# A change to a kernel

A Trainium2 kernel in Tile. Each change is traced through the code before it is run; then its result is given, and at the end why.

## The inputs

From the reference program:

~~~python
D_MODEL = 2048
BATCH = 1
SEQ = 256
DEPTH = 1
HEAD_DIM = 64
N_Q_HEADS = 16
N_KV_HEADS = 2
GQA_GROUP = N_Q_HEADS // N_KV_HEADS
ATTN_WIDTH = N_Q_HEADS * HEAD_DIM
KV_WIDTH = N_KV_HEADS * HEAD_DIM
WINDOW = 128
BLOCK = 128
MIX_WIDTH = D_MODEL
CONV_WIDTH = MIX_WIDTH - ATTN_WIDTH
CONV_GROUP_SIZE = 64
N_CONV_GROUPS = CONV_WIDTH // CONV_GROUP_SIZE
CONV_KERNEL = 31
IN_WIDTH = ATTN_WIDTH + 2 * KV_WIDTH + 2 * CONV_WIDTH
D_FF = 5632
LN_EPS = 1e-5
DEEPNORM_ALPHA = (2.0 * DEPTH) ** 0.25
DEEPNORM_BETA = (8.0 * DEPTH) ** -0.25
ATTN_SCALE = 1.0 / math.sqrt(HEAD_DIM)
kernel_name = "hymba_swa_sink_conformer_conv_macaron_deepnorm"
_drawn_inputs = setup_inputs
def setup_inputs(seed: int = 0) -> dict:
    key = jax.random.key(seed)
    ks = jax.random.split(key, 24)
    L = DEPTH
    nrm = lambda k, shape, s: jax.random.normal(k, shape, jnp.float32) * s
    gain = lambda k, n: 1.0 + nrm(k, (L, n), 0.02)
    return {
        "x": nrm(ks[0], (BATCH, SEQ, D_MODEL), 1.0),
        "ffn1_w_gate": nrm(ks[1], (L, D_MODEL, D_FF), D_MODEL ** -0.5),
        "ffn1_w_up": nrm(ks[2], (L, D_MODEL, D_FF), D_MODEL ** -0.5),
        "ffn1_w_down": nrm(ks[3], (L, D_FF, D_MODEL), D_FF ** -0.5 * DEEPNORM_BETA),
        "ln1_g": gain(ks[4], D_MODEL),
        "ln1_b": nrm(ks[5], (L, D_MODEL), 0.02),
        "w_in": nrm(ks[6], (L, D_MODEL, IN_WIDTH), D_MODEL ** -0.5),
        "b_in": nrm(ks[7], (L, IN_WIDTH), 0.02),
        "attn_sinks": nrm(ks[8], (L, N_Q_HEADS), 0.5),
        "conv_dw_w": nrm(ks[9], (L, CONV_KERNEL, CONV_WIDTH), CONV_KERNEL ** -0.5),
        "conv_dw_b": nrm(ks[10], (L, CONV_WIDTH), 0.02),
        "conv_ln_g": gain(ks[11], CONV_WIDTH),
        "conv_ln_b": nrm(ks[12], (L, CONV_WIDTH), 0.02),
        "w_out": nrm(ks[13], (L, MIX_WIDTH, D_MODEL), MIX_WIDTH ** -0.5 * DEEPNORM_BETA),
        "b_out": nrm(ks[14], (L, D_MODEL), 0.02),
        "ln2_g": gain(ks[15], D_MODEL),
        "ln2_b": nrm(ks[16], (L, D_MODEL), 0.02),
        "ffn2_w_gate": nrm(ks[17], (L, D_MODEL, D_FF), D_MODEL ** -0.5),
        "ffn2_w_up": nrm(ks[18], (L, D_MODEL, D_FF), D_MODEL ** -0.5),
        "ffn2_w_down": nrm(ks[19], (L, D_FF, D_MODEL), D_FF ** -0.5 * DEEPNORM_BETA),
        "ln3_g": gain(ks[20], D_MODEL),
        "ln3_b": nrm(ks[21], (L, D_MODEL), 0.02),
    }
def setup_inputs(seed=0):
    import zlib
    import numpy as np
    out = dict(_drawn_inputs(seed))
    spreads = {}
    factors = {'ln1_g': 2.81,
     'b_in': 6.866,
     'attn_sinks': 48.72,
     'conv_dw_b': 6.252,
     'conv_ln_g': 102.507,
     'conv_ln_b': 102.192,
     'b_out': 29.601,
     'ln2_g': 2.712,
     'ln2_b': 2.874,
     'ln3_g': 23.669,
     'ln3_b': 22.844,
     'ln1_b': 5.714}
    for name, (base, spread) in spreads.items():
        noise = np.random.default_rng([zlib.crc32(name.encode()), seed]).standard_normal(out[name].shape)
        drawn = base * np.exp(spread * noise) if base else spread * noise
        out[name] = __import__('jax').numpy.asarray(drawn.astype(out[name].dtype))
    for name, factor in factors.items():
        out[name] = (out[name] * factor).astype(out[name].dtype)
    return out
~~~

## The kernel

This version passes the check below. Parts that the changes do not touch are left out, as marked.

~~~python
import math
from contextlib import ExitStack
import concourse.bass as bass
import concourse.tile as tile
from concourse import mybir
from concourse._compat import with_exitstack
from concourse.masks import make_identity
F32 = mybir.dt.float32
F32R = mybir.dt.float32r
BF16 = mybir.dt.bfloat16
I32 = mybir.dt.int32
AF = mybir.ActivationFunctionType
ALU = mybir.AluOpType
AX = mybir.AxisListType
PSUM = bass.MemoryType.PSUM
P = 128
D = 2048
S = 256
DFF = 5632
KT = D // P
JT = DFF // P
JA = 24
JG = 2
NC_ = D // 512
HD = 64
NT = 8
CK = 31
ALPHA = 2.0 ** 0.25
SCALE = 1.0 / math.sqrt(HD)
EPS = 1e-5
NEG = -1e30
RSQRT_SEED = float(0x5F3759DF)
RAW_BUFS = 4
RING = 8
LEAD = 7
SKEW = 6
BEHIND = 7
LAST = 8
BC = 6
ORDER = "ccqqccqqccqqcc"
CAP = 1.6
FILL = 4.0
CONV_AT = (1, 3, 1)
HB = 5
TURNS = 4
WARM = 15
POOL_FIRST = (2, 3)
POOL_SPLITS = range(8, 76)
ZB = 5
LN_AT = (
# ... lines 51 to 53 left out
ATT = ((1, 1, 3, 3, 6, 8, 9), (1, 2, 4, 4, 6, 8, 9))
ENGINES = {getattr(mybir.EngineType, e) for e in ("PE", "DVE", "Activation", "Pool", "SP")}
class Steps:
    def __init__(self, nc, pool, sources, head, pooled, xT, x_raw, xcat):
        self.nc, self.pool, self.sources, self.head, self.pooled = nc, pool, sources, head, pooled
        self.xT, self.x_raw, self.xcat = xT, x_raw, xcat
        self.loaded = self.open = self.whole = self.done = self.used = self.now = 0
        self.jobs, self.ready = [], {}
        self.later, self.background, self.backlog = [], None, 0.0
        self.most = len(sources)
        n = KT // 2
        self.order = [g * n + t for t in range(TURNS) for g in range(2)]
        self.order += [g * n + t for g in range(2) for t in range(TURNS, n)]
    def get_x(self, k0, nk):
        k = slice(k0, k0 + nk)
        src = self.xT[k0 // 2].rearrange("p (k n) -> p k n", k=2)
        self.nc.sync.dma_start(self.x_raw[:, k], src)
        self.jobs.append((None, self.x_raw[:, k], self.xcat[:, k]))
    def get(self, raw, n, at, width):
        src = self.sources[n][:, at : at + width] if n >= 4 else self.head[n, at // 512]
        self.nc.sync.dma_start(raw[:, at : at + width], src)
        self.jobs.append((n, raw[:, at : at + width], at))
    def raw(self):
        n = self.loaded
        self.loaded += 1
        self.open += 1
        return self.pool.tile([P, 1024], F32, tag="raw", name=f"raw{n}", bufs=RAW_BUFS)
# ... lines 81 to 96 left out
    def split(self):
        nc = self.nc
        n, raw, at = self.jobs.pop(0)
        if n is None:
            nc.scalar.copy(at[:, :, 0, :], raw)
            nc.vector.tensor_tensor(out=at[:, :, 1, :], in0=raw, in1=at[:, :, 0, :].bitcast(F32), op=ALU.subtract)
        else:
            if n not in self.ready:
                self.ready[n] = [
                    self.pool.tile([P, 1024], F32R, tag=t, name=f"{t}{n}", bufs=RING) for t in ("hi", "lo")
                ]
            cols = slice(at, at + raw.shape[1])
            hi, lo = (t[:, cols] for t in self.ready[n])
            nc.scalar.copy(hi, raw)
            eng = nc.gpsimd if n in self.pooled else nc.vector
            eng.tensor_tensor(out=lo, in0=raw, in1=hi.bitcast(F32), op=ALU.subtract)
            if eng is nc.vector:
                self.vector(1.16, 1.3)
            if cols.stop == 1024:
                self.whole = n + 1
        while self.jobs and self.jobs[0][0] == "free":
            self.jobs.pop(0)
            self.open -= 1
            self.load()
    def ahead(self, most):
        while most > 0 and self.jobs:
            n = self.jobs[0][0]
            if n is not None and n >= min(self.used + LEAD, self.done + RING, self.most):
                break
            self.split()
            most -= 1
    def take(self):
        n = self.used
        self.used += 1
        while n >= self.whole:
            self.split()
        return self.ready.pop(n)
    def release(self):
        self.done += 1
    def until(self, n=None):
        self.most = len(self.sources) if n is None else self.used + n
    def at(self, delay, work, after=False):
        self.later.append((self.now + delay, after, work))
    def vector(self, us, ready=0.0):
        self.backlog = max(self.backlog, ready) + us
    def tensor(self, us):
        self.backlog = max(0.0, self.backlog - us)
    def tick(self, us):
        self.tensor(us)
        if self.background is not None:
            self.background()
    def step(self, us=2.6):
        self.now += 1
        self.tensor(us)
        for after in (False, True):
            due = [x for x in self.later if x[0] <= self.now and x[1] == after]
            self.later = [x for x in self.later if not (x[0] <= self.now and x[1] == after)]
            for x in due:
                x[2]()
            if not after:
                self.ahead(2)
        if self.background is not None:
            self.background()
@with_exitstack
def hybrid_layer(
    ctx: ExitStack, tc: tile.TileContext, xT, head, x, wu1, wd1, win, wout, wu2, wd2,
    rows, ln_cols, b_in, b_tok, sinks, cw, cpar, out,
):
    nc = tc.nc
    const = ctx.enter_context(tc.tile_pool(name="const", bufs=1))
    small = ctx.enter_context(tc.tile_pool(name="small", bufs=4))
    wpool = ctx.enter_context(tc.tile_pool(name="wpool", bufs=1))
    act = ctx.enter_context(tc.tile_pool(name="act", bufs=1))
    psA = ctx.enter_context(tc.tile_pool(name="psA", bufs=2, space=PSUM))
    psB, psC = (ctx.enter_context(tc.tile_pool(name=n, bufs=2, space=PSUM)) for n in ("psB", "psC"))
    xcat = act.tile([P, KT, 2, S], F32R, tag="xcat", name="xcat0")
    sources = []
    def add_ffn(wu, wd):
        for j0, j1 in ((0, JA), (JA, JT)):
            for g in range(j0 // JG, j1 // JG):
                sources.extend(wu[g, q, h] for q in range(4) for h in range(2))
            for c in range(NC_):
                sources.extend(wd[c, g, h] for g in range(j0 // 4, j1 // 4) for h in range(2))
    add_ffn(wu1, wd1)
    first = len(sources)
    sources.extend(win[i, h] for i in range(26) for h in range(2))
    for half in (0, 1):
        for c in range(NC_):
            sources.extend(wout[c, 2 * half + g, h] for g in range(2) for h in range(2))
    second = len(sources)
    add_ffn(wu2, wd2)
    pooled = {first + i for i in POOL_SPLITS}
    for n in (first, second):
        pooled |= {n + i for i in POOL_FIRST}
    pooled.add(second + BEHIND - 1)
    xt = act.tile([P, 2, D], F32, tag="xt", name="xt")
    st = Steps(nc, wpool, sources, head, pooled, xT, xt.rearrange("p b (k n) -> p (b k) n", n=S), xcat)
    st.load()
    ones = act.tile([P, 1024], BF16, tag="z", name="ones", bufs=ZB)
    nc.vector.memset(ones[:, :256], 1.0)
    idle = psA.tile([P, 2, 512], F32, tag="gu", name="idle")
    for _ in range(WARM):
        nc.tensor.matmul(idle[:, 0, :256], ones[:, :P], ones[:, :256], start=True, stop=True)
    ident = const.tile([P, P], F32, name="ident")
    make_identity(nc, ident)
    mask = const.tile([P, 3 * P], BF16, name="mask")
    nc.gpsimd.memset(mask, 0.0)
    for lo_, base, mult, step in ((0, 0, 1, -1), (P, -1, -1, 1), (2 * P, 0, 1, -1)):
        nc.gpsimd.affine_select(
            out=mask[:, lo_ : lo_ + P], in_=mask[:, lo_ : lo_ + P], compare_op=ALU.is_ge,
            fill=NEG, base=base, pattern=[[step, P]], channel_multiplier=mult,
        )
    bias = const.tile([P, 26], F32, name="bias")
    cw_sb = const.tile([P, NT, CK], F32, name="cw_sb")
    cp_sb = const.tile([P, 3, NT], F32, name="cp_sb")
    psink = const.tile([P, NT, 2, 2], F32, name="psink")
    nsink = const.tile([P, NT, 2, 2], F32, name="nsink")
    def load_constants():
        nc.sync.dma_start(bias, b_in)
        nc.sync.dma_start(cw_sb, cw)
        nc.sync.dma_start(cp_sb, cpar)
        nc.sync.dma_start(
            psink, sinks.rearrange("t b h -> (t b h)").partition_broadcast(P).rearrange("p (t b h) -> p t b h", t=NT, b=2)
        )
        nc.gpsimd.tensor_scalar(out=nsink, in0=psink, scalar1=-1.0, scalar2=None, op0=ALU.mult)
        nc.gpsimd.tensor_scalar(out=bias[:, 18:], in0=bias[:, 18:], scalar1=0.5, scalar2=None, op0=ALU.mult)
        nc.gpsimd.tensor_scalar(out=cw_sb, in0=cw_sb, scalar1=0.5, scalar2=None, op0=ALU.mult)
    def load_tokens(b):
        nc.sync.dma_start(xt[:, b], x[b * P : (b + 1) * P, :])
        st.at(4, lambda: nc.scalar.mul(xt[:, b], xt[:, b], ALPHA))
    def row_chunk(r, c, name):
        t = act.tile([P, 512], F32, tag="bc", name=name, bufs=BC)
        nc.sync.dma_start(t, rows[r, c * 512 : (c + 1) * 512].partition_broadcast(P))
        return t
    waiting = []
    def settle():
        if waiting:
            waiting.pop(0)()
    def evacuate(ps, b, c, factor, stats, stay=False, at=0):
        width = ps.shape[1]
        x_ = xt[:, b, c * 512 + at : c * 512 + at + width]
        y = ps if stay else x_
        nc.vector.scalar_tensor_tensor(out=y, in0=ps, scalar=factor, in1=x_, op0=ALU.mult, op1=ALU.add)
        st.vector(0.66, 0.3)
        if stats is not None:
            settle()
            w = 512 * NC_ // stats[b].shape[1]
            for g in range(0, width, w):
                nc.vector.bn_stats(out=stats[b][:, (512 * c + at + g) // w, :], in_=y[:, g : g + w])
    def new_stats(name, parts=1):
        tiles = [small.tile([P, NC_ * (1 + b), 6], F32, tag=f"st{b}", name=f"{name}{b}", bufs=1) for b in range(2)]
        return [t[:, : NC_ * (parts if b else 1)] for b, t in enumerate(tiles)]
    def rsqrt(var, y, between=()):
        v = small.tile([P, 1], F32, tag="rs_v", name="rs_v")
        w = small.tile([P, 1], F32, tag="rs_w", name="rs_w")
        t = small.tile([P, 1], F32, tag="rs_t", name="rs_t")
# ... lines 253 to 263 left out
    def norm_to_features(b, stats, par, gcol, xc):
# ... lines 265 to 267 left out
        def turn(c):
            if c % 2 == 0:
                tps.append(psA.tile([P, 2, 4, P], F32, tag="gu", name=f"tp{b}_{c}"))
            tp = tps[c // 2][:, c % 2]
            for k in range(4):
                nc.tensor.transpose(tp[:, k], zs[c][:, k * P : (k + 1) * P], ident)
        def scale(c):
            tp = tps[c // 2][:, c % 2]
            k4, cols = slice(4 * c, 4 * c + 4), slice(b * P, (b + 1) * P)
            full = zs[c].rearrange("p (k n) -> p k n", k=4)
            for k in range(4):
                g, be = (lnp[:, gcol + n, 4 * c + k : 4 * c + k + 1] for n in range(2))
                nc.scalar.activation(full[:, k], tp[:, k], AF.Identity, scale=g, bias=be)
            nc.scalar.copy(xc[:, k4, 0, cols], full)
            waiting.append(lambda: nc.vector.tensor_tensor(
                out=xc[:, k4, 1, cols], in0=full, in1=xc[:, k4, 0, cols].bitcast(F32), op=ALU.subtract
            ))
        def centre(c):
            zs[c] = act.tile([P, 512], F32, tag="z", name=f"z{b}_{c}", bufs=ZB)
            nc.vector.scalar_tensor_tensor(
                out=zs[c], in0=xt[:, b, c * 512 : (c + 1) * 512], scalar=mv[:, 0:1],
                in1=rp.to_broadcast([P, 512]), op0=ALU.subtract, op1=ALU.mult,
            )
# ... lines 291 to 295 left out
        rp = (psB, psC)[b].tile([P, 512], F32, tag="acc", name=f"rp{b}")[:, 0:1]
        nc.vector.tensor_copy(rp, r)
        for at, plan in LN_AT[b].items():
# ... lines 299 to 304 left out
        def scale():
            for b in range(2):
                nc.vector.tensor_scalar(
                    out=par[:, b, 3:4], in0=par[:, b, 2:3], scalar1=ALPHA, scalar2=None, op0=ALU.mult
                )
                nc.vector.tensor_scalar(
                    out=par[:, b, 1:2], in0=par[:, b, 0:1], scalar1=par[:, b, 3:4], scalar2=-1.0,
                    op0=ALU.mult, op1=ALU.mult,
                )
# ... lines 314 to 332 left out
    def norm_to_rows(b, stats, par, gb, store, kept):
# ... lines 334 to 337 left out
        def parts(c):
            at = 0
            for y in ins[c]:
                yield y, slice(at, at + y.shape[1])
                at += y.shape[1]
        def scaled(c):
            for y, cols in parts(c):
                nc.vector.scalar_tensor_tensor(
                    out=y, in0=y, scalar=mv[:, 0:1], in1=gb[c][0][:, cols], op0=ALU.subtract, op1=ALU.mult
                )
        def last(c):
            for y, cols in parts(c):
                nc.vector.scalar_tensor_tensor(
                    out=ys[c][:, cols], in0=y, scalar=r, in1=gb[c][1][:, cols], op0=ALU.mult, op1=ALU.add
                )
            store(b, c, ys[c], nc.sync)
        if b == 0:
            scaled(0)
            rsqrt(mv[:, 1:2], r, [lambda c=c: scaled(c) for c in range(1, NC_)])
        else:
            s = small.tile([P, 1], F32, tag="rs_v", name="rs_s")
            w = small.tile([P, 1], F32, tag="rs_w", name="rs_w")
            t = small.tile([P, 1], F32, tag="rs_t", name="rs_t")
            y = small.tile([P, 1], F32, tag="rs_y", name="rs_y")
            nc.scalar.activation(s, mv[:, 1:2], AF.Sqrt, bias=eps)
            nc.vector.tensor_scalar(out=w, in0=mv[:, 1:2], scalar1=EPS, scalar2=-0.5, op0=ALU.add, op1=ALU.mult)
            nc.vector.tensor_scalar(out=par[:, b, 3:4], in0=mv[:, 0:1], scalar1=-1.0, scalar2=None, op0=ALU.mult)
            nc.scalar.activation(ys[0], ys[0], AF.Identity, bias=par[:, b, 3:4])
            nc.vector.reciprocal(y, s)
            nc.gpsimd.tensor_scalar(out=t, in0=y, scalar1=y, scalar2=w, op0=ALU.mult, op1=ALU.mult)
            nc.gpsimd.tensor_scalar(out=r, in0=t, scalar1=1.5, scalar2=y, op0=ALU.add, op1=ALU.mult)
            nc.gpsimd.tensor_tensor(out=ys[0], in0=ys[0], in1=gb[0][0], op=ALU.mult)
            nc.scalar.mul(ys[0], ys[0], r)
            nc.gpsimd.tensor_tensor(out=ys[0], in0=ys[0], in1=gb[0][1], op=ALU.add)
        if b == 0:
            for c in range(NC_):
                last(c)
        else:
            for work, c in ((scaled, 1), (scaled, 2), (last, 1), (last, 2), (scaled, 3)):
                work(c)
            last(3)
            store(b, 0, ys[0], nc.scalar)
    def mm3(ps, s_hi, s_lo, m_hi, m_lo, start, stop):
        nc.tensor.matmul(ps, s_hi, m_hi, start=start, stop=False)
        nc.tensor.matmul(ps, s_hi, m_lo, start=False, stop=False)
        nc.tensor.matmul(ps, s_lo, m_hi, start=False, stop=stop)
    def token_mm(ps, lhs, k0, t, nk, b, w):
        for q in range(2):
            k = 2 * t + q
            at = (slice(None), k0 + k, slice(b * P, (b + 1) * P))
            n = slice(q * 512, (q + 1) * 512)
            mm3(ps, lhs[0][at], lhs[1][at], w[0][:, n], w[1][:, n], k == 0, k == nk - 1)
    def token_mm_part(ps, lhs, t, nk, b, w, low):
        for q in range(2):
            k = 2 * t + q
            at = (slice(None), k, slice(b * P, (b + 1) * P))
            n = slice(q * 512, (q + 1) * 512)
            if low:
                nc.tensor.matmul(ps, lhs[1][at], w[0][:, n], start=False, stop=k == nk - 1)
            else:
                nc.tensor.matmul(ps, lhs[0][at], w[0][:, n], start=k == 0, stop=False)
                nc.tensor.matmul(ps, lhs[0][at], w[1][:, n], start=False, stop=False)
    def token_group(xc, skew):
        lhs = (xc[:, :, 0, :], xc[:, :, 1, :])
        ps = [(psB, psC)[b].tile([P, 512], F32, tag="acc", name=f"grp{b}") for b in range(2)]
        held = []
        for b in range(2 if skew else 0):
            for t in range(skew):
                if b == 0:
                    held.append(st.take())
                token_mm_part(ps[b], lhs, t, KT, b, held[t], False)
                if t > 0:
                    token_mm_part(ps[b], lhs, t - 1, KT, b, held[t - 1], True)
                    if b == 1:
                        st.release()
                if t == skew - 1:
                    token_mm_part(ps[b], lhs, t, KT, b, held[t], True)
                    if b == 1:
                        st.release()
                st.step()
        for t in range(skew, KT // 2):
            w = st.take()
            for b in range(2):
                token_mm(ps[b], lhs, 0, t, KT, b, w)
            st.release()
            st.step()
        return ps
    def first_groups(xc, done):
        lhs = (xc[:, :, 0, :], xc[:, :, 1, :])
        both = [[p.tile([P, 512], F32, tag="acc", name=f"grp{b}") for b, p in enumerate((psB, psC))]]
        gu = psA.tile([P, 2, 512], F32, tag="gu", name="grp")
        both.append([gu[:, 0], gu[:, 1]])
        n = 0
        while n < len(st.order):
            if n < 2 * TURNS:
                w = [st.take(), st.take()]
                t = st.order[n]
                for q in range(2):
                    for g in range(2):
                        if n + q == 0:
                            begin(both[g], lhs, w[g])
                            continue
                        for b in range(2):
                            k = 2 * t + q
                            at = (slice(None), k, slice(b * P, (b + 1) * P))
                            cols = slice(q * 512, (q + 1) * 512)
                            mm3(both[g][b], lhs[0][at], lhs[1][at], w[g][0][:, cols], w[g][1][:, cols], False, False)
                    if q == 0:
                        st.tick(2.72)
                for g in range(2):
                    st.release()
                    st.step(1.36)
                n += 2
                continue
            g, t = divmod(st.order[n], KT // 2)
            w = st.take()
            for b in range(2):
                token_mm(both[g][b], lhs, 0, t, KT, b, w)
            st.release()
            st.step()
            if t == KT // 2 - 1:
                done(g, both[g])
            n += 1
    def begin(ps, lhs, w):
        for i, (x_, y) in enumerate(((0, 0), (1, 0), (0, 1))):
            for b in range(2):
                nc.tensor.matmul(
                    ps[b], lhs[x_][:, 0, b * P : (b + 1) * P], w[y][:, :512], start=i == 0, stop=False
                )
    def tokens_by_pairs(lhs, k0, nk, factor):
        half = nk // 2
        for c in range(NC_):
            sums = [psB.tile([P, 512], F32, tag="acc", name=f"acc{b}") for b in range(2)]
            for t in range(0, half, 2):
                pair = []
                for b in range(2):
                    for n in range(2):
                        if b == 0:
                            pair.append(st.take())
                        token_mm(sums[b], lhs, k0, t + n, nk, b, pair[n])
                        if b == 1:
                            st.release()
                        if n == 0:
                            st.tick(1.36)
                    if t == half - 2:
                        evacuate(sums[b], b, c, factor, None)
                    st.step(1.36)
    def tokens_by(lhs, k0, nk, factor, stats, finish, kept=None, lag=0):
        half = nk // 2
        order = [(c, t) for c in range(NC_) for t in range(half)]
        skew = 0 if finish is None else SKEW if kept is None else LAST
        held, sums, halves = [], {}, []
        for n, (c, t) in enumerate(order):
            if t == 0:
                sums[c] = [psB.tile([P, 512], F32, tag="acc", name="acc0")]
                if kept is not None and c in (1, 2):
                    gu = psA.tile([P, 2, 512], F32, tag="gu", name="acc1")
                    sums[c].append(gu[:, 0])
                    halves.append(gu[:, 1, :256])
                else:
                    sums[c].append(psC.tile([P, 512], F32, tag="acc", name="acc1"))
                if kept is not None and c > 0:
                    kept[1, c] = [sums[c][1]] if c < NC_ - 1 else halves
            w = st.take()
            token_mm(sums[c][0], lhs, k0, t, nk, 0, w)
            if t == half - 1:
                evacuate(sums[c][0], 0, c, factor, stats)
            held.append((c, t, w))
            behind = lag if n < half - 1 else 0 if n < len(order) - skew else len(order)
            while len(held) > behind:
                c1, t1, w1 = held.pop(0)
                token_mm(sums[c1][1], lhs, k0, t1, nk, 1, w1)
                st.release()
            if t == half - 1 and not held:
                evacuate(sums[c][1], 1, c, factor, stats, kept is not None and c > 0)
            if n == len(order) - 1 and skew:
                finish(0)
            st.step()
        for n, (c, t, w) in enumerate(held):
            if kept is not None and n == skew - 2:
                for h, ps in enumerate(halves):
                    for _, t, w in held[n:]:
                        for q in range(2):
                            k = 2 * t + q
                            at = (slice(None), k0 + k, slice(P, 2 * P))
                            m = slice(q * 512 + h * 256, q * 512 + (h + 1) * 256)
                            mm3(ps, lhs[0][at], lhs[1][at], w[0][:, m], w[1][:, m], k == nk - 4, k == nk - 1)
                    evacuate(ps, 1, c, factor, stats, True, h * 256)
                for _ in range(2):
                    st.release()
                finish(1)
                break
            ends = kept is not None and n == skew - 3
            token_mm(sums[c][1], lhs, k0, t, 2 * t + 2 if ends else nk, 1, w)
            if ends:
                evacuate(sums[c][1], 1, c, factor, None)
            st.release()
            if t == half - 1:
                evacuate(sums[c][1], 1, c, factor, stats, kept is not None and c > 0)
            if n == skew - 1:
                finish(1)
            st.step()
    def ffn(xc, tag, skew, begun, prepare, finish, kept=None):
        with tc.tile_pool(name=f"ffn{tag}", bufs=2) as pool:
            for part, (j0, j1) in enumerate(((0, JA), (JA, JT))):
                n = j1 - j0
                hh = pool.tile([P, JA, S], F32R, tag="hh", name=f"hh{part}", bufs=1)
                hl = pool.tile([P, JA, S], F32R, tag="hl", name=f"hl{part}", bufs=1)
                def group(j, ps, hh=hh, hl=hl):
                    ht = pool.tile([P, 2, JG * P], F32, tag="ht", name="ht")
                    hf = pool.tile([P, JG, S], F32, tag="hf", name="hf")
                    for b in range(2):
                        sl = pool.tile([P, JG * P], F32, tag="sl", name="sl")
                        nc.scalar.activation(sl, ps[b][:, : JG * P], AF.Silu)
                        nc.vector.tensor_tensor(out=ht[:, b], in0=sl, in1=ps[b][:, JG * P :], op=ALU.mult)
                    def turn(f):
                        for t in range(4):
                            src = ht[32 * t : 32 * t + 32].rearrange("p b (j f n) -> p f b j n", j=JG, n=32)
                            dst = hf[32 * f : 32 * f + 32].rearrange("p j (b t n) -> p t b j n", b=2, n=32)
                            nc.vector.transpose(dst[:, t], src[:, f])
                    def split():
                        js = slice(j, j + JG)
                        nc.scalar.copy(hh[:, js], hf)
                        nc.vector.tensor_tensor(out=hl[:, js], in0=hf, in1=hh[:, js].bitcast(F32), op=ALU.subtract)
                    for f in range(4):
                        st.at(1 + f, lambda f=f: turn(f), True)
                    st.at(5, split, True)
                j = 0
                if xc is xcat and part == 0:
                    first_groups(xc, lambda g, ps: group(g * JG, ps))
                    begun()
                    j = 2 * JG
                while j < n:
                    first = part == 0 and j == 0
                    group(j, token_group(xc, skew if first else 0))
                    if first:
                        begun()
                    j += JG
                if part == 1:
                    prepare(pool)
                stats = new_stats(f"st{tag}", 1 if kept is None else 2) if part == 1 else None
                tokens_by((hh, hl), 0, n, 0.5, stats, (lambda b: finish(b, stats)) if part == 1 else None,
                          kept if part == 1 else None)
    def params(name):
        return small.tile([P, 2, 4], F32, tag=name, name=name, bufs=1)
    lnp = const.tile([P, 4, KT], F32, name="lnp")
    const.tile([P, 40], F32, name="fill")
    def begun1():
        load_constants()
        nc.sync.dma_start(lnp, ln_cols)
        for b in range(2):
            st.at(8 + 4 * b, lambda b=b: load_tokens(b))
    x1 = act.tile([P, KT, 2, S], F32R, tag="xcat", name="xcat1")
    par1, par2, par3 = params("par1"), params("par2"), params("par3")
    ffn(xcat, "1", 0, begun1, lambda pool: None, lambda b, s: norm_to_features(b, s, par1, 0, x1))
    x2 = mixer(tc, nc, locals())
    rows3, kept = [], {}
    eps = small.tile([P, 1], F32, tag="eps", name="eps", bufs=1)
    nc.gpsimd.memset(eps, EPS)
    def prepare3(pool):
        nc.scalar.activation(small.tile([P, 1], F32, tag="rs_v", name="rs_s"), eps, AF.Sqrt)
        for c in range(NC_):
            g = pool.tile([P, 512], F32, tag="g3", name=f"g3{c}", bufs=NC_)
            nc.sync.dma_start(g, rows[5, c * 512 : (c + 1) * 512].partition_broadcast(P))
            rows3.append((g, row_chunk(6, c, f"b3{c}")))
    def store(b, c, y, queue):
        queue.dma_start(out[b * P : (b + 1) * P, c * 512 : (c + 1) * 512], y)
    ffn(
        x2, "2", BEHIND, lambda: residuals(par2, 3, None, nc.vector, 4, 6), prepare3,
        lambda b, s: norm_to_rows(b, s, par3, rows3, store, kept), kept,
    )
def mixer(tc, nc, env):
    act, small, st = env["act"], env["small"], env["st"]
    psA, psB, psC = env["psA"], env["psB"], env["psC"]
    xt, x1, mm3, tokens_by = env["xt"], env["x1"], env["mm3"], env["tokens_by"]
    bias, cw_sb, cp_sb, nsink, psink = (env[k] for k in ("bias", "cw_sb", "cp_sb", "nsink", "psink"))
    ident, mask = env["ident"], env["mask"]
    blk = [slice(b * P, (b + 1) * P) for b in range(2)]
    with tc.tile_pool(name="mix", bufs=1) as pool:
        mh = pool.tile([P, 2 * NT, S], F32R, name="mh")
        ml = pool.tile([P, 2 * NT, S], F32R, name="ml")
        cv = pool.tile([P, NT, S], F32, name="cv")
        bk = act.tile([P, 512], F32, tag="bc", name="bk", bufs=BC)
        nc.sync.dma_start(bk, env["b_tok"].partition_broadcast(P))
        grp = env["token_group"](x1, SKEW)
        kvq = pool.tile([P, 2, 512], F32, name="kvq")
        kT = pool.tile([P, S], F32, name="kT")
        qTs = {t: pool.tile([P, S], F32, tag="qT", name="qT", bufs=3) for t in range(2)}
# ... lines 626 to 628 left out
        def turn_first():
            tq = psA.tile([P, 2, 512], F32, tag="gu", name="tq")
            for b in range(2):
                for n, col in enumerate((0, 2, 3)):
                    nc.tensor.transpose(
                        tq[:, n // 2, (n % 2) * S + b * P : (n % 2) * S + (b + 1) * P],
                        kvq[:, b, col * P : (col + 1) * P], ident,
                    )
            nc.scalar.copy(kT, tq[:, 0, :S])
            nc.scalar.copy(qTs[0], tq[:, 0, S:])
            nc.scalar.copy(qTs[1], tq[:, 1, :S])
            for i in range(2):
                st.at(1, lambda i=i: attend(i))
        st.at(1, turn_first)
        env["residuals"](env["par1"], 0, 2, nc.gpsimd, 3, 8)
# ... lines 644 to 659 left out
        def joined(ps, out, bias_col=None):
            part = pool.tile([P, S], F32, tag="sg", name="part", bufs=2)
            nc.scalar.copy(part, ps[:, S:])
            taps(FILL)
            if bias_col is None:
                nc.vector.tensor_tensor(out=out, in0=ps[:, :S], in1=part, op=ALU.add)
            else:
                nc.vector.scalar_tensor_tensor(
                    out=out, in0=ps[:, :S], scalar=bias_col, in1=part, op0=ALU.add, op1=ALU.add
                )
            st.vector(0.45, 0.9)
        hcs = [pool.tile([P, CK - 1 + S], F32, name=f"hc{i}") for i in range(HB)]
# ... lines 672 to 674 left out
        def start(lane, i, hc, taps_, ends):
            acc = psC.tile([P, 512], F32, tag="acc", name="conv")[:, :S]
            last = len(taps_) - 1 if ends else None
            lane.extend((k, n == 0, n == last, i, hc, acc) for n, k in enumerate(taps_))
            return acc
# ... lines 680 to 690 left out
        def taps(cap=CAP):
# ... lines 692 to 700 left out
            if not any(lanes) and len(starts) > NT:
                starts.pop()()
        def tap(k, first, last, i, hc, acc):
            out, x_, w = cv[:, i] if last else acc, hc[:, k : k + S], cw_sb[:, i, k : k + 1]
            if not first:
                nc.vector.scalar_tensor_tensor(out=out, in0=x_, scalar=w, in1=acc, op0=ALU.mult, op1=ALU.add)
            elif k == 0:
                nc.vector.tensor_scalar(
                    out=out, in0=x_, scalar1=w, scalar2=cp_sb[:, 0, i : i + 1], op0=ALU.mult, op1=ALU.add
                )
            else:
                nc.vector.tensor_scalar(out=out, in0=x_, scalar1=w, scalar2=None, op0=ALU.mult)
        def gate(i, ps):
            sg = pool.tile([P, S], F32, tag="sg", name="sg", bufs=2)
            joined(ps, ps[:, :S])
            nc.scalar.activation(sg, ps[:, :S], AF.Tanh, bias=bias[:, 18 + i : 19 + i], scale=0.5)
            return sg
        def glu(i, ps, sg):
            hc = hcs[i % HB]
            joined(ps, ps[:, :S], bias[:, 10 + i : 11 + i])
            nc.vector.scalar_tensor_tensor(
                out=hc[:, CK - 1 :], in0=sg, scalar=1.0, in1=ps[:, :S], op0=ALU.add, op1=ALU.mult
            )
            st.vector(0.42)
            todo.append((i, hc))
        spans = [slice(0, P), slice(P, 3 * P)]
        def attend(i):
            qT = qTs.pop(i)
            sc = psA.tile([P, 2, 512], F32, tag="gu", name="sc")
# ... lines 730 to 735 left out
            nm = small.tile([P, 2, 2], F32, tag="nm", name="nm")
            sm = small.tile([P, 2, 2], F32, tag="sm", name="sm")
            pr = pool.tile([P, 2, 3 * P], F32, tag="pr", name="pr", bufs=2)
            pT = pool.tile([P, 2, 3 * P], F32, tag="pT", name="pT", bufs=2)
# ... lines 740 to 756 left out
            def exps():
                for h in range(2):
                    for b in range(2):
                        nc.scalar.activation(
                            pr[:, h, spans[b]], sc[:, h, spans[b]], AF.Exp, bias=nm[:, b, h : h + 1], scale=SCALE,
                            accum_out=sm[:, b, h : h + 1],
                        )
                nc.scalar.activation(se, sk, AF.Exp)
            def shares():
                nc.vector.tensor_tensor(out=sm, in0=se, in1=sm, op=ALU.add)
                nc.vector.reciprocal(sm, sm)
                st.vector(0.4, 0.5)
            def divide():
                for h in range(2):
                    for b in range(2):
                        nc.scalar.mul(pr[:, h, spans[b]], pr[:, h, spans[b]], sm[:, b, h : h + 1])
            def turn():
                tp = psA.tile([P, 2, 512], F32, tag="gu", name="tp")
                for h in range(2):
                    for n in range(3):
                        nc.tensor.transpose(
                            tp[:, h, n * P : (n + 1) * P], pr[:, h, n * P : (n + 1) * P], ident
                        )
                nc.scalar.copy(pT, tp[:, :, : 3 * P])
                st.tensor(0.7)
                tps.append(tp)
            def values():
                o = tps[0][:, :, 3 * P :]
                st.tensor(0.9)
                rows = [slice(h * HD, (h + 1) * HD) for h in range(2)]
                for n, (ob, vb, start, stop) in enumerate(((0, 0, True, True), (1, 0, True, False), (1, 1, False, True))):
                    for h, r in enumerate(rows):
                        nc.tensor.matmul(o[r, ob], v[vb][:, r], pT[:, h, n * P : (n + 1) * P], start=start, stop=stop)
            def keep():
                o = tps[0][:, :, 3 * P :]
                m = [x_[:, i].rearrange("p (b n) -> p b n", b=2) for x_ in (mh, ml)]
                nc.scalar.copy(m[0], o)
                nc.vector.tensor_tensor(out=m[1], in0=o, in1=m[0].bitcast(F32), op=ALU.subtract)
                st.vector(0.4, 1.0)
# ... lines 796 to 799 left out
        st.background = taps
        nconv, nq = 0, 2
        for kind in ORDER:
            ps = psB.tile([P, 512], F32, tag="acc", name=f"in_{kind}")
            features(ps)
            if kind == "c":
                sg = gate(nconv, ps)
                st.step(1.13)
                ps = psB.tile([P, 512], F32, tag="acc", name="in_a")
# ... lines 809 to 811 left out
            else:
                qTs[nq] = pool.tile([P, S], F32, tag="qT", name="qT", bufs=3)
# ... lines 814 to 819 left out
        def channel_norm(b):
            tk = psA.tile([P, 2, 512], F32, tag="gu", name="tk")
            cst = small.tile([P, 2, 6], F32, tag="cst", name="cst")
            mv = small.tile([P, 2], F32, tag="mv", name=f"cmv{b}")
            r = small.tile([P, 1], F32, tag="cr", name=f"cr{b}")
# ... lines 825 to 828 left out
            def normed():
                for c in range(2):
                    nc.vector.bn_stats(out=cst[:, c], in_=tk[:, c])
                nc.vector.bn_aggr(out=mv, in_=cst.rearrange("p c s -> p (c s)"))
                env["rsqrt"](mv[:, 1:2], r)
                for c in range(2):
                    nc.vector.tensor_scalar(
                        out=cv[:, 4 * c : 4 * c + 4, blk[b]], in0=tk[:, c].rearrange("p (i n) -> p i n", i=4),
                        scalar1=mv[:, 0:1], scalar2=r, op0=ALU.subtract, op1=ALU.mult,
                    )
            def swish():
                zt = psA.tile([P, 2, 512], F32, tag="gu", name="zt")
                for i in range(NT):
                    nc.tensor.transpose(zt[:, i // 4, (i % 4) * P : (i % 4 + 1) * P], cv[:, i, blk[b]], ident)
                for c in range(2):
                    sw = act.tile([P, 4, P], F32, tag="z", name="sw", bufs=ZB)
                    for n in range(4):
# ... lines 846 to 849 left out
                        )
                    m = [x_[:, NT + 4 * c : NT + 4 * c + 4, blk[b]] for x_ in (mh, ml)]
                    nc.scalar.copy(m[0], sw)
                    nc.vector.tensor_tensor(out=m[1], in0=sw, in1=m[0].bitcast(F32), op=ALU.subtract)
            st.at(CONV_AT[0], normed)
            st.at(CONV_AT[1] + b, swish)
        def conv_end():
            if any(lanes) or todo:
                return taps()
            st.background = None
            channel_norm(0)
            st.at(CONV_AT[2], lambda: channel_norm(1))
        st.background = conv_end
        env["tokens_by_pairs"]((mh, ml), 0, NT, 1.0)
        while st.background is not None:
            st.step()
        while any(x_[0] - st.now < 8 for x_ in st.later):
            st.step()
        stats = env["new_stats"]("stm")
        x2 = act.tile([P, KT, 2, S], F32R, tag="xcat", name="xcat2")
        tokens_by(
            (mh, ml), NT, NT, 1.0, stats, lambda b: env["norm_to_features"](b, stats, env["par2"], 2, x2), lag=1
        )
    return x2
def _layout(inputs):
    import numpy as np
    f = {k: np.asarray(v) for k, v in inputs.items()}
    x = f["x"][0]
    def cols(w, n):
        return halves(w.reshape(KT, P, n, P).transpose(2, 1, 0, 3).reshape(n, P, KT * P))
    def halves(w):
        return w.reshape(w.shape[:-1] + (2, 1024)).swapaxes(-2, -3)
    def rows_of(w):
        n = w.shape[0] // (4 * P)
        m = w.shape[1] // 512
        return w.reshape(n, 4, P, m, 512).transpose(3, 0, 2, 1, 4).reshape(m, n, P, 2048)
    def steps_of(w):
        return halves(rows_of(w))
    def up(g, u):
        both = [w.reshape(D, JT // JG, 1, JG * P) for w in (g, u)]
        return steps_of(np.concatenate(both, axis=2).reshape(D, 2 * DFF))
    heads = np.stack([np.arange(NT), np.arange(NT) + NT], axis=1)
    qcols = (heads.reshape(-1)[:, None] * HD + np.arange(HD)).reshape(-1)
    order = np.concatenate([qcols, np.arange(1024, 3328)])
    w_in, b_in = f["w_in"][0][:, order], f["b_in"][0][order]
    win = cols(w_in, 26)
    seq, nc_, nq = [], 0, 2
    for kind in ORDER:
        if kind == "c":
            seq += [18 + nc_, 10 + nc_]
            nc_ += 1
        else:
            seq.append(nq)
            nq += 1
    wu1 = np.ascontiguousarray(up(f["ffn1_w_gate"][0], f["ffn1_w_up"][0]))
    n = KT // 2
    turns = [g * n + t for t in range(TURNS) for g in range(2)] + [g * n + t for g in range(2) for t in range(TURNS, n)]
    wu1[:2] = wu1[:2].reshape(2 * n, P, 1024)[turns].reshape(2, 4, 2, P, 1024)
    head = wu1[0, :2].reshape(4, P, 2, 512).transpose(0, 2, 1, 3)
    first = np.concatenate([np.arange(1024, 1280), np.arange(2 * P)])
    w_out = f["w_out"][0]
    w_out = np.concatenate([w_out[qcols], w_out[1024:]], axis=0)
    return {
        "xT": x.T.reshape(KT // 2, 2, P, S).transpose(0, 2, 1, 3).reshape(KT // 2, P, 2 * S),
        "head": head,
        "x": x,
        "wu1": wu1,
        "wd1": steps_of(f["ffn1_w_down"][0]),
        "win": np.concatenate([steps_of(w_in[:, first])[0], win[seq]]),
        "wout": steps_of(w_out),
        "wu2": up(f["ffn2_w_gate"][0], f["ffn2_w_up"][0]),
        "wd2": steps_of(f["ffn2_w_down"][0]),
        "rows": np.stack([f[k][0] for k in ("ln1_g", "ln1_b", "b_out", "ln2_g", "ln2_b", "ln3_g", "ln3_b")]),
        "ln_cols": np.stack(
            [f[k][0].reshape(KT, P).T for k in ("ln1_g", "ln1_b", "ln2_g", "ln2_b")], axis=1
        ),
        "b_in": b_in.reshape(26, P).T,
        "b_tok": b_in[first],
        "sinks": np.stack([f["attn_sinks"][0].reshape(2, NT).T] * 2, axis=1),
        "cw": f["conv_dw_w"][0].T.reshape(NT, P, CK).transpose(1, 0, 2),
        "cpar": np.stack([f[k][0].reshape(NT, P).T for k in ("conv_dw_b", "conv_ln_g", "conv_ln_b")], axis=1),
    }
def kernel(**inputs):
# ... lines 933 to 937 left out
    for name, a in _layout(inputs).items():
        a = np.ascontiguousarray(a)
        arrays[f"in_{name}"] = a
        args.append(nc.dram_tensor(f"in_{name}", a.shape, mybir.dt.from_np(a.dtype), kind="ExternalInput").ap())
    args.append(nc.dram_tensor("out_0", (S, D), F32, kind="ExternalOutput").ap())
# ... lines 943 to 945 left out
    r = run(nc, [arrays], core_ids=[0])
    return r.results[0]["out_0"].reshape(1, S, D)
~~~

## The check

Each version is built for the chip and then run in the instruction-level simulator with its race detector on. The run must end, and the outputs must be finite and agree with the reference within bounds. A version can fail by a data race, a semaphore race, a deadlock, NaN or inf, wrong values, a read of memory that it has not written, or a refusal by the build. The simulator fills memory that was never written with NaN and refuses most reads of bytes that still belong to an earlier tile. Tile gives a tile its slot at its first write; tiles of one tag take their slots in the order in which the code first writes them, while other ready work may be reordered; a deadlock over slots is found when the kernel is built. The race detector takes semaphore waits and drains, with what follows from them, as order. Queue order serves between TensorE's matmuls and transposes, except in the row-tile case below; on another engine it does not order a compute instruction's write after an earlier compute instruction's read, whatever the distance. It also counts as data races, when nothing orders them, two engines on one PSUM bank and 32-partition quadrant, reads included; two matmuls from different row tiles of one tiling mode into one bank and quadrant; and two Pool instructions in which different Q7 cores both read or both write the same 16 partitions, the cores being counted from each operand's start partition. A wait on an engine's compute instruction covers its earlier compute instructions. Most reads of SBUF or PSUM bytes last written under another tensor's name are refused, padding included.

## Change 1, to the kernel above

~~~diff
--- before.py
+++ after.py
@@ -19,7 +19,7 @@
 DFF = 5632
 KT = D // P
 JT = DFF // P
-JA = 24
+PARTS = ((0, 16), (16, 32), (32, 44))
 JG = 2
 NC_ = D // 512
 HD = 64
@@ -167,12 +167,13 @@
     small = ctx.enter_context(tc.tile_pool(name="small", bufs=4))
     wpool = ctx.enter_context(tc.tile_pool(name="wpool", bufs=1))
     act = ctx.enter_context(tc.tile_pool(name="act", bufs=1))
+    dram = ctx.enter_context(tc.tile_pool(name="dram", bufs=2, space=bass.MemoryType.DRAM))
     psA = ctx.enter_context(tc.tile_pool(name="psA", bufs=2, space=PSUM))
     psB, psC = (ctx.enter_context(tc.tile_pool(name=n, bufs=2, space=PSUM)) for n in ("psB", "psC"))
     xcat = act.tile([P, KT, 2, S], F32R, tag="xcat", name="xcat0")
     sources = []
     def add_ffn(wu, wd):
-        for j0, j1 in ((0, JA), (JA, JT)):
+        for j0, j1 in PARTS:
             for g in range(j0 // JG, j1 // JG):
                 sources.extend(wu[g, q, h] for q in range(4) for h in range(2))
             for c in range(NC_):
@@ -381,12 +382,16 @@
         nc.tensor.matmul(ps, s_hi, m_hi, start=start, stop=False)
         nc.tensor.matmul(ps, s_hi, m_lo, start=False, stop=False)
         nc.tensor.matmul(ps, s_lo, m_hi, start=False, stop=stop)
+    def block(x_, k, b):
+        if len(x_.shape) == 3:
+            return x_[:, k, b * P : (b + 1) * P]
+        return x_[:, k // 4, b, k % 4]
     def token_mm(ps, lhs, k0, t, nk, b, w):
         for q in range(2):
             k = 2 * t + q
-            at = (slice(None), k0 + k, slice(b * P, (b + 1) * P))
+            x_ = [block(y, k0 + k, b) for y in lhs]
             n = slice(q * 512, (q + 1) * 512)
-            mm3(ps, lhs[0][at], lhs[1][at], w[0][:, n], w[1][:, n], k == 0, k == nk - 1)
+            mm3(ps, *x_, w[0][:, n], w[1][:, n], k == 0, k == nk - 1)
     def token_mm_part(ps, lhs, t, nk, b, w, low):
         for q in range(2):
             k = 2 * t + q
@@ -519,9 +524,9 @@
                     for _, t, w in held[n:]:
                         for q in range(2):
                             k = 2 * t + q
-                            at = (slice(None), k0 + k, slice(P, 2 * P))
+                            x_ = [block(y, k0 + k, 1) for y in lhs]
                             m = slice(q * 512 + h * 256, q * 512 + (h + 1) * 256)
-                            mm3(ps, lhs[0][at], lhs[1][at], w[0][:, m], w[1][:, m], k == nk - 4, k == nk - 1)
+                            mm3(ps, *x_, w[0][:, m], w[1][:, m], k == nk - 4, k == nk - 1)
                     evacuate(ps, 1, c, factor, stats, True, h * 256)
                 for _ in range(2):
                     st.release()
@@ -539,45 +544,60 @@
             st.step()
     def ffn(xc, tag, skew, begun, prepare, finish, kept=None):
         with tc.tile_pool(name=f"ffn{tag}", bufs=2) as pool:
-            for part, (j0, j1) in enumerate(((0, JA), (JA, JT))):
+            for part, (j0, j1) in enumerate(PARTS):
                 n = j1 - j0
-                hh = pool.tile([P, JA, S], F32R, tag="hh", name=f"hh{part}", bufs=1)
-                hl = pool.tile([P, JA, S], F32R, tag="hl", name=f"hl{part}", bufs=1)
-                def group(j, ps, hh=hh, hl=hl):
-                    ht = pool.tile([P, 2, JG * P], F32, tag="ht", name="ht")
-                    hf = pool.tile([P, JG, S], F32, tag="hf", name="hf")
+                ends = part == len(PARTS) - 1
+                hh, hl = (
+                    pool.tile([P, n // 4, 2, 4, P], F32R, tag=t, name=f"{t}{part}", bufs=1) for t in ("hh", "hl")
+                )
+                gated = []
+                def group(g, ps, hh=hh, hl=hl, gated=gated):
+                    if g % 2 == 0:
+                        gated[:] = [pool.tile([P, 4, 2, P], F32, tag="ht", name="ht")]
+                    f = slice(2 * (g % 2), 2 * (g % 2) + 2)
                     for b in range(2):
                         sl = pool.tile([P, JG * P], F32, tag="sl", name="sl")
                         nc.scalar.activation(sl, ps[b][:, : JG * P], AF.Silu)
-                        nc.vector.tensor_tensor(out=ht[:, b], in0=sl, in1=ps[b][:, JG * P :], op=ALU.mult)
-                    def turn(f):
+                        sides = (x_.rearrange("p (f n) -> p f n", f=2) for x_ in (sl, ps[b][:, JG * P :]))
+                        nc.vector.tensor_tensor(out=gated[0][:, f, b], in0=next(sides), in1=next(sides), op=ALU.mult)
+                    if g % 2:
+                        st.at(1, lambda ht=gated[0]: turn(g // 2, ht), True)
+                def turn(g, ht):
+                    hr = pool.tile([P, 4, 2 * P], F32, tag="ht", name="hr")
+                    nc.vector.transpose(hr.rearrange("p f n -> p (f n)"), ht.rearrange("p f b n -> p (f b n)"))
+                    st.vector(1.2)
+                    far = dram.tile([4, 32, 4, 2 * P], F32, tag="far", name="far")
+                    def write():
                         for t in range(4):
-                            src = ht[32 * t : 32 * t + 32].rearrange("p b (j f n) -> p f b j n", j=JG, n=32)
-                            dst = hf[32 * f : 32 * f + 32].rearrange("p j (b t n) -> p t b j n", b=2, n=32)
-                            nc.vector.transpose(dst[:, t], src[:, f])
-                    def split():
-                        js = slice(j, j + JG)
-                        nc.scalar.copy(hh[:, js], hf)
-                        nc.vector.tensor_tensor(out=hl[:, js], in0=hf, in1=hh[:, js].bitcast(F32), op=ALU.subtract)
-                    for f in range(4):
-                        st.at(1 + f, lambda f=f: turn(f), True)
-                    st.at(5, split, True)
+                            nc.sync.dma_start(far[:, :, t].rearrange("f r n -> r f n"), hr[32 * t : 32 * t + 32])
+                    def read():
+                        hf = pool.tile([P, 8 * P], F32, tag="ht", name="hf")
+                        nc.sync.dma_start(hf, far.rearrange("f r t n -> (f r) (t n)"))
+                        st.at(2, lambda: split(hf), True)
+                    def split(hf):
+                        full = hf.rearrange("p (t k i) -> p k t i", t=4, k=8)
+                        hi, lo = (x_[:, g].rearrange("p b j (t i) -> p (b j) t i", t=4) for x_ in (hh, hl))
+                        nc.scalar.copy(hi, full)
+                        nc.vector.tensor_tensor(out=lo, in0=full, in1=hi.bitcast(F32), op=ALU.subtract)
+                        st.vector(1.2)
+                    st.at(1, write, True)
+                    st.at(2, read, True)
                 j = 0
                 if xc is xcat and part == 0:
-                    first_groups(xc, lambda g, ps: group(g * JG, ps))
+                    first_groups(xc, group)
                     begun()
                     j = 2 * JG
                 while j < n:
                     first = part == 0 and j == 0
-                    group(j, token_group(xc, skew if first else 0))
+                    group(j // JG, token_group(xc, skew if first else 0))
                     if first:
                         begun()
                     j += JG
-                if part == 1:
+                if ends:
                     prepare(pool)
-                stats = new_stats(f"st{tag}", 1 if kept is None else 2) if part == 1 else None
-                tokens_by((hh, hl), 0, n, 0.5, stats, (lambda b: finish(b, stats)) if part == 1 else None,
-                          kept if part == 1 else None)
+                stats = new_stats(f"st{tag}", 1 if kept is None else 2) if ends else None
+                tokens_by((hh, hl), 0, n, 0.5, stats, (lambda b: finish(b, stats)) if ends else None,
+                          kept if ends else None)
     def params(name):
         return small.tile([P, 2, 4], F32, tag=name, name=name, bufs=1)
     lnp = const.tile([P, 4, KT], F32, name="lnp")
@@ -597,7 +617,7 @@
     def prepare3(pool):
         nc.scalar.activation(small.tile([P, 1], F32, tag="rs_v", name="rs_s"), eps, AF.Sqrt)
         for c in range(NC_):
-            g = pool.tile([P, 512], F32, tag="g3", name=f"g3{c}", bufs=NC_)
+            g = act.tile([P, 512], F32, tag="z", name=f"g3{c}", bufs=ZB)
             nc.sync.dma_start(g, rows[5, c * 512 : (c + 1) * 512].partition_broadcast(P))
             rows3.append((g, row_chunk(6, c, f"b3{c}")))
     def store(b, c, y, queue):
@@ -885,6 +905,8 @@
         return w.reshape(n, 4, P, m, 512).transpose(3, 0, 2, 1, 4).reshape(m, n, P, 2048)
     def steps_of(w):
         return halves(rows_of(w))
+    def turned(w):
+        return w.reshape(JT // 4, 4, 4, 32, D).swapaxes(1, 2).reshape(DFF, D)
     def up(g, u):
         both = [w.reshape(D, JT // JG, 1, JG * P) for w in (g, u)]
         return steps_of(np.concatenate(both, axis=2).reshape(D, 2 * DFF))
@@ -914,11 +936,11 @@
         "head": head,
         "x": x,
         "wu1": wu1,
-        "wd1": steps_of(f["ffn1_w_down"][0]),
+        "wd1": steps_of(turned(f["ffn1_w_down"][0])),
         "win": np.concatenate([steps_of(w_in[:, first])[0], win[seq]]),
         "wout": steps_of(w_out),
         "wu2": up(f["ffn2_w_gate"][0], f["ffn2_w_up"][0]),
-        "wd2": steps_of(f["ffn2_w_down"][0]),
+        "wd2": steps_of(turned(f["ffn2_w_down"][0])),
         "rows": np.stack([f[k][0] for k in ("ln1_g", "ln1_b", "b_out", "ln2_g", "ln2_b", "ln3_g", "ln3_b")]),
         "ln_cols": np.stack(
             [f[k][0].reshape(KT, P).T for k in ("ln1_g", "ln1_b", "ln2_g", "ln2_b")], axis=1
~~~

### Trace

1. The diff, hunk by hunk.
 - `JA` becomes `PARTS`: three parts of 16, 16 and 12 blocks.
 - A DRAM pool `dram` with two buffers is added.
 - `add_ffn` walks `PARTS`.
 - `block` indexes a stationary operand in either layout, in `token_mm` and in the `halves` branch.
 - `ffn`: `hh`/`hl` become `[P, n // 4, 2, 4, P]`. `ht`, `hr` and `hf` share tag `ht`. Each pair of groups gets one vector transpose, four DMAs to `far`, one DMA back, and a split.
 - `g3` moves to act tag `z`.
 - `turned` permutes the rows of both down weights.

2. Source order. Per FFN, up gives 64 + 64 + 48 = 176 entries and down gives 32 + 32 + 24 = 88, so 264 as before. `second` is unchanged, and the weights are requested in the order the loops take them: `wd[c, g, h]` covers g 0..3, 4..7, 8..10, and 2 entries per g match half = 8, 8, 6. `JA` has no remaining use in the printed lines.

3. Does the new layout match the weight permutation? `ht[p, f, b, n]` holds token p of block b, feature 128f + n. After 32x32 blocks are transposed, `hr[32t + r, f, 128b + 32c + i]` is token 32t + i, feature 128f + 32c + r. `far[f, r, t, n]` receives it, and `hf` has partition (f r) and free (t, b, c, i). The split puts it at `hh[(f r), g, b, c, 32t + i]`. So block k = 4g + c holds feature 512g + 128f + 32c + r on partition 32f + r. `turned` reshapes to (g, f, c, r) and swaps f with c, giving row 128(4g + c) + 32f + r. They agree. `block` reads `x_[:, k // 4, b, k % 4]`; for the 3-D `mh`, `xc`-style operands it takes the old index. Values close.

4. Legality. `nc.vector.transpose` runs SBUF to SBUF on [128, 1024], both sides multiples of 32, which the Trainium skill's VectorE page gives as its block transpose. The DMAs are same-dtype F32 from SP; the SBUF sides `hr[32t : 32t + 32]` and `hf` take partitions from dim 0, except that the source order is r, f, n with r the partition, so this also holds. `far` is DRAM and may be permuted. The read follows four writes into one Tile tile, so Tile adds the completion waits.

5. Slots of tag `ht`, 2 × 4 KiB. First writes run ht0, hr0, hf0, ht1, hr1. hr0 takes the second slot; hf0 needs ht0's slot, free after the transpose; ht1 needs hr0's slot, free after the four writes. Those writes are emitted one step after the transpose, long before the next pair. No cycle. In SBUF, `hh`+`hl` fall from 48 to 32 KiB, `g3` leaves this pool with 8 KiB, and `ht`+`hf` stay at 8 KiB; space shrinks.

6. `g3` in tag `z`: four 2 KiB tiles on five slots. Earlier `z` tiles belong to the warm-up (`ones`), `norm_to_features` and `swish`, whose reads are finished by the matmuls of the second FFN. The in-place `ys[0]` before any write in `norm_to_rows` indicates no fresh tile there, though its opening lines are left out. Nothing printed shows a fault.

7. `tokens_by` with `LAST` = 8 but half = 6: 24 steps. At n = 16 and 17 the held entries are (2,4), (2,5), then (3,0)..(3,5). The evacuation of `sums[2][1]` is skipped at n = 17 since `held` is not empty. The held loop reaches (2,5) at n = 1 and evacuates it there. At n = 5 the entry is (3,3), which ends at k = 7. At n = 6, t = 4 and 5 give k = 8..11, and `k == nk - 4` = 8 starts the halves. Eight held weights equal `RING`. The arithmetic closes. FFN1 holds six, all of c = 3.

8. When is the last quad of `hh` written, compared with its first read? Let now = N when the last odd `group` is called; `token_group` has already taken all its steps. `st.at(1, lambda ht=gated[0]: turn(g // 2, ht), True)` is due at N+1. Inside, `st.at(1, write, True)` is due at N+2 and `st.at(2, read, True)` at N+3. Inside `read`, `st.at(2, lambda: split(hf), True)` is due at N+5. `prepare` takes no step. `tokens_by` calls `st.step()` once at the end of each n, so iteration n ends at N + n + 1, and `split` is emitted at the end of iteration 4.

9. Parts of 16: the last quad is k = 12..15, first read at t = 6, iteration 6. The split was emitted at the end of iteration 4, so it comes first. This part closes for both 16-block parts.

10. Part of 12: the last quad is k = 8..11. Iteration 4 has c = 0, t = 4 and runs `token_mm(sums[c][0], lhs, k0, t, nk, 0, w)` with k = 8 and 9, reading `hh[:, 2, 0, 0]` and `hh[:, 2, 0, 1]`, and the same in `hl`. Only four steps have run by then, up to N+4: turn, write and read are emitted, `split` is not. Could anything else advance the clock? `lag` is 0 and only delays block 1 anyway; `st.take()` calls `split` of the weight stream, which does not touch `now`; `evacuate` waits for t = 5. Nothing does.

11. So the matmul precedes the writer in program order. Tile builds dependencies from program order, so it orders the later split after this read rather than before. What lies there? Quads 0 and 1 of `hh2` were written earlier, so the tile has its slot. Quad 2 spans 8..12 KiB of the single `hh` slot, last written under `hh1`. The read meets another tile's bytes. This occurs in FFN1's last part on every schedule.

12. Weighing. Steps 2 to 7 leave no fault in the printed lines. Step 10 is certain and comes early, in FFN1, before the mixer. The delay of five steps fits half = 8 but misses half = 6 by one step. The forecast is a refused read of `hh2`/`hl2` bytes still belonging to `hh1`/`hl1`.

Verdict before the run: it reads memory that it has not written, or goes out of bounds (chance of passing: 4 in 100).

### Result

The version read memory that it had not written, or went out of bounds.

~~~text
RuntimeError: Attempt to read data for sbuf tensor hh2_3943 (id: 682) accessed memory that's potentially conflicting with
  - hh1_2085 (line 551, id: 364)
~~~

## Trying a fix

Step 10 finds it: `hh2_3943` is part 2's tile, read at iteration 4 before `split`, over bytes of `hh1_2085` (line 551). `split` must be emitted by N+4; shortening only its delay after `read` supplies that for both FFNs and keeps the other stages' spacing.

~~~diff
--- before.py
+++ after.py
@@ -574,5 +574,5 @@
                         hf = pool.tile([P, 8 * P], F32, tag="ht", name="hf")
                         nc.sync.dma_start(hf, far.rearrange("f r t n -> (f r) (t n)"))
-                        st.at(2, lambda: split(hf), True)
+                        st.at(1, lambda: split(hf), True)
                     def split(hf):
                         full = hf.rearrange("p (t k i) -> p k t i", t=4, k=8)
~~~

`split` is now emitted at N+4, at the end of iteration 3, just before the matmuls on k = 8. Parts of 16 keep two iterations of room. No tile, slot or first-write order changes, so slots should stay free of deadlock. What remains is a second fault hidden until now: the uneven held tail in the last FFN with half = 6, the `z` slots of `g3`, or left-out lines. None shows in print. Chance of passing: 88 in 100.

The patched version passed the check.

The run confirms that emitting `split` at N+4 cures the fault in both FFNs, and that the uneven tail and `g3` in tag `z` pass in the simulator; the patched version was not run on a chip. No order is added beyond what the read needs. It gives up one step between the DMA in `read` and the copy that waits for it, and leaves the 12-block part no spare iteration.

## Why change 1 failed

The rule is from the code and message: the writer must be emitted before its reader, since Tile makes a read wait only for writes that come earlier in program order. The passing kernel also ran its split at N+5, but its last pair was first read at t = 11 or t = 9. A chip would be harmed: the code multiplies `hh1` activations by the weights of the third part (not run).

The trace in hindsight. The forecast was right. Step 10 decided it, on step 8's clock, and step 11 names the stale bytes that the message reports. The counts hold on recount: 264 source entries, 48 to 32 KiB for `hh` and `hl`, eight held weights. Step 6 rests on the left-out opening of `norm_to_rows` and infers the home of `ys`; the patched version keeps `g3` in tag `z` and passes, so that doubt closes for the simulator. The patched version also keeps the feature permutation of step 3, the tag `ht` slots of step 5 and the held tail of step 7.

To carry over. When a change lengthens a delayed producer chain or shortens the part that consumes it, count in `st.step()` calls when the last write is emitted and at which iteration its block is first read, for the shortest part.
